# A change to a kernel

A Trainium2 kernel in raw Bass. Each change is traced through the code before it is run; then its result is given, and at the end why.

## The inputs

From the reference program:

~~~python
D_MODEL = 1024
BATCH = 1
SEQ = 512
DEPTH = 1
DEC_BATCH = 8
DEC_SEQ = 8
PAST_LEN = 1024
PAGE_SIZE = 128
SSM_WIDTH = D_MODEL // 2
SSM_GROUP = 16
SSM_GROUPS = SSM_WIDTH // SSM_GROUP
SSM_STATE = 64
N_HEADS = 8
N_KV_HEADS = 2
Q_PER_KV = N_HEADS // N_KV_HEADS
HEAD_DIM = 64
ATTN_WIDTH = N_HEADS * HEAD_DIM
KV_WIDTH = N_KV_HEADS * HEAD_DIM
WINDOW = 128
ROPE_DIM = HEAD_DIM // 4
ROPE_THETA = 500000.0
SPLITS = [SSM_WIDTH, SSM_WIDTH + ATTN_WIDTH, SSM_WIDTH + ATTN_WIDTH + KV_WIDTH,
          SSM_WIDTH + ATTN_WIDTH + 2 * KV_WIDTH, SSM_WIDTH + ATTN_WIDTH + 2 * KV_WIDTH + D_MODEL]
IN_WIDTH = SSM_WIDTH + ATTN_WIDTH + 2 * KV_WIDTH + 2 * D_MODEL
PEER_HEADS = 8
PEER_KEYS = 128
PEER_EXPERTS = PEER_KEYS * PEER_KEYS
PEER_KEY_DIM = 128
PEER_HALF = PEER_KEY_DIM // 2
PEER_TOPK = 16
PEER_BLOCK = 128
ALPHA = (2.0 * DEPTH) ** 0.25
BETA = (8.0 * DEPTH) ** -0.25
LN_EPS = 1e-5
NEG_INF = -1e30
kernel_name = "hybrid_s5_swa_peer_deepnorm_step"
~~~

The reference program's inputs, by name, type and shape:

~~~text
x_prompt: float32 [1, 512, 1024]
x_sample: float32 [8, 8, 1024]
cache_k_win: float32 [1, 8, 128, 2, 64]
cache_v_win: float32 [1, 8, 128, 2, 64]
state_ssm_re: float32 [1, 8, 32, 64]
state_ssm_im: float32 [1, 8, 32, 64]
w_in: float32 [1, 1024, 3328]
b_in: float32 [1, 3328]
ssm_a_re: float32 [1, 32, 64]
ssm_a_im: float32 [1, 32, 64]
ssm_log_dt: float32 [1, 32]
ssm_b_re: float32 [1, 32, 64, 16]
ssm_b_im: float32 [1, 32, 64, 16]
ssm_c_re: float32 [1, 32, 16, 64]
ssm_c_im: float32 [1, 32, 16, 64]
ssm_d: float32 [1, 512]
w_glu: float32 [1, 512, 2048]
b_glu: float32 [1, 2048]
attn_sinks: float32 [1, 8]
w_attn_up: float32 [1, 512, 1024]
w_out: float32 [1, 1024, 1024]
ln1_g: float32 [1, 1024]
ln1_b: float32 [1, 1024]
peer_wq: float32 [1, 1024, 1024]
peer_k1: float32 [1, 8, 128, 64]
peer_k2: float32 [1, 8, 128, 64]
peer_u: float32 [1, 16384, 1024]
peer_v: float32 [1, 16384, 1024]
ln2_g: float32 [1, 1024]
ln2_b: float32 [1, 1024]
~~~

## The kernel

This version passes the check below. Parts that the changes do not touch are left out, as marked.

~~~python
import math
from contextlib import ExitStack
import numpy as np
import concourse.bass as bass
from concourse import mybir
F32, U32 = mybir.dt.float32, mybir.dt.uint32
ALU, ACT = mybir.AluOpType, mybir.ActivationFunctionType
AX = mybir.AxisListType.X
DM, SEQ, NSEQ, STEP, PAST = 1024, 512, 8, 8, 1024
SSM, G, GC, NS = 512, 32, 16, 64
NH, NKV, HD, WIN, ROPE = 8, 2, 64, 128, 16
HP = NH // NKV
NE, KEYS, TOPK, HALF = 16384, 128, 16, 64
TOK = NSEQ * STEP + SEQ
CH = TOK // STEP
GP = G // 2
KT = DM // 128
ALPHA, EPS, NEG = 2.0 ** 0.25, 1e-5, -1e30
TILES = [(0, 64)] + [(64 + 128 * j, 128) for j in range(4)]
GROUPS = [[1, 0], [2, 3, 4]]
COLS = [(0, 192), (192, 384)]
FIRST = 24
# ... lines 23 to 29 stand in the diff
NQ = 128 + 64 + 128
STEP_SLOTS = 4
ACT_LAG, GATE_LAG, DIAG_LAG, ADD_LAG = 5, 9, 10, 13
# ... lines 33 to 45 stand in the diff
          ("sinkp", NH), ("sinks", NKV), ("iota", TOPK), ("bqkv", 768)]
SM, _c = {}, 0
for _n, _w in _SMALL:
    SM[_n] = (_c, _c + _w)
    _c += _w
SMC = _c
def n_slots(t):
    return 64 if t == 0 else 128
# ... lines 54 to 60 stand in the diff
         ("s", 0, 1), ("gates", 0, 4), ("gates", 0, 5), ("pv", 0, 1), ("gates", 0, 6), ("gates", 0, 7), ("y", 0), ("y", 1), ("ht",)]
    s += [("merge", 0, m) for m in range(8)]
    s += [("wo", 1), ("wo", 0), ("xt", 1), ("xt", 0)] + [("wq", 0, h) for h in range(4)] + [("sc", 1, 0)]
# ... lines 64 to 71 stand in the diff
    for n, (j, kv) in enumerate(parts):
        mix.append([("pv", j, kv)] + ([("s", *parts[n + 1])] if n + 1 < len(parts) else []) + ([("gates", 1, n)] if n < AHEAD else []))
    for m in range(8):
        mix += [[("gates", 1, m)]] if m >= AHEAD else []
# ... lines 76 to 88 stand in the diff
    for n in range(1, 4):
        mix[wq + n].append(("top", 3, n))
    q = 0
    def spread(entries, until):
        nonlocal q
        out, first, at, total = [], q, 0, sum(SPAN[item[0]] for entry in entries for item in entry)
        for entry in entries:
            while q < until and (q - first) * total <= at * (until - first):
                out += slot_items(q)
                q += 1
            out += entry
            at += sum(SPAN[item[0]] for item in entry)
        while q < until:
            out += slot_items(q)
            q += 1
        return out
    s += spread(mix, SLOTS_MIX)
    chunks = [[("tr", 0, 0), ("tr", 0, 1), ("tr", 1, 0), ("tr", 1, 1)]]
# ... lines 107 to 130 stand in the diff
    s += [("m", 0), ("m", 1)]
    for c in range(CHUNKS):
        s += [("m", c + 2)] if c + 2 < AHEAD_CHUNKS else []
        s += [("tr", c + 3, 0)] if AHEAD_CHUNKS <= c + 3 < CHUNKS else []
        s += [("h", c + 2)] if AHEAD_CHUNKS <= c + 2 < CHUNKS else []
        while q < end and (q - first) * total <= at * (end - first):
            s += slot_items(q)
            q += 1
        s += [("tr", c + 3, 1)] if AHEAD_CHUNKS <= c + 3 < CHUNKS else []
        s.append(("v", c))
        at += spans[c]
    assert q == end
    return s + [("final", t) for t in DENSE]
# ... lines 144 to 196 left out
class Plan:
    def __init__(self):
        self.items = schedule()
        self.filled, self.drained, self.before, self.bank = {}, {}, {}, {}
        self.passed, self.index, self.pieces, self.stream, self.last_use = {}, {}, [], [], {}
        scores = self.items.index(("sc", ORDER[0], 0))
        scores_read = 0
        last, n, counts, turn, kinds = {}, 0, {"D": 0, "A": 0, "S": 0, "V": 0}, 0, {}
        for at, item in enumerate(self.items):
            kinds[item[0]] = kinds.get(item[0], 0) + 1
            self.index[item] = kinds[item[0]]
            for key, who, pieces in item_jobs(item):
                if key[0] == "po":
                    bank = 6 + key[2]
                elif key[0] in ("tr", "h"):
                    early = key[1] < AHEAD_CHUNKS
# ... lines 213 to 239 left out
def hybrid_step(nc, io):
# ... lines 241 to 248 left out
    all_gates = nc.dram_tensor("gates_of_all_experts", (NE * DT, 1), F32, kind="Internal").ap()
    acts_out = nc.dram_tensor("early_activations", (AHEAD_CHUNKS, 128, DT), F32, kind="Internal").ap()
    ctx = ExitStack()
    with ctx:
        def sb(name, shape, dt=F32):
            return ctx.enter_context(nc.sbuf_tensor(name, shape, dt))
        def sem(name):
            return ctx.enter_context(nc.semaphore(name))
        wring = sb("wring", [128, PIECES, 1024])
        small = sb("small", [128, SMC])
        xT = sb("xT", [128, KT, TOK])
        hgT = sb("hgT", [128, 4, TOK])
# ... lines 261 to 264 left out
        stat = sb("stat", [128, 80])
# ... lines 266 to 276 left out
        def view(at, *dims):
            v = R[:, at:at + math.prod(dims)]
            if len(dims) == 2:
                v = v.rearrange("p (a b) -> p a b", a=dims[0])
            if len(dims) == 3:
                v = v.rearrange("p (a b c) -> p a b c", a=dims[0], b=dims[1])
            if len(dims) == 4:
                v = v.rearrange("p (a b c d) -> p a b c d", a=dims[0], b=dims[1], c=dims[2])
            return v
# ... lines 286 to 299 left out
        early = hgT[:, :, :].rearrange("p a b -> p (a b)")
        zt = [early[:, 0:768]] + [view(a, 768) for a in (30240, 23936, 24704, 25472)]
        qs = early[:, 768:1024].rearrange("p (b n) -> p b n", b=NSEQ)
        qTg = [early[:, 1024:1536].rearrange("p (h n) -> p h n", h=4), view(26240, 4, 384)]
# ... lines 304 to 313 left out
        q2P0 = view(23296, NH, WIN)
        q2B = [view(31488, 384)] + [wring[:, 2 * ((h - 1) // 2), 384 * ((h - 1) % 2):384 * ((h - 1) % 2) + 384] for h in range(1, NH)]
        def q2T(t, h):
            if t > 1:
                return q2B[h][:, rel(t):rel(t) + TILES[t][1]]
            return q2P0[:, h, :] if t else hgT[:, h // 2, 64 * (h % 2):64 * (h % 2) + 64]
# ... lines 320 to 332 stand in the diff
        diag = small[:, SM["bb"][0]:SM["cc"][1]].rearrange("p (a b) -> p a b", a=DIAGS)
        cand = view(13056, TOPK, TOPK)
        eq = view(13056, NH * TOPK // 2, TOPK)
        acc = view(14080, DM)
        scr = view(2048, 256)
        v16, i16f = view(2304, 2, NH, TOPK), view(2560, 2, NH, TOPK)
        top = view(2816, NH, TOPK)
        posf, ef = view(2944, 2, NH * TOPK), view(3200, 2, NH * TOPK)
        gts, gtf = view(3456, 2, 128), view(3712, 64)
        hdot, hact, aact = view(3776, 2, 128), view(4032, 2, 128), view(4288, 2, 128)
        i16 = view(4544, 2, NH, TOPK).bitcast(U32)
        pos = view(4800, NH, TOPK).bitcast(U32)
        pos2 = view(4928, 2, NH * TOPK).bitcast(U32)
        idx, idxf = view(5184, 2, 128).bitcast(U32), view(5440, 64).bitcast(U32)
        bank = [ctx.enter_context(nc.psum_tensor(f"bank{i}", [128, 512], F32)) for i in range(8)]
        filled = sem("bank_filled")
        drained = {"D": sem("bank_drained_by_vector"), "A": sem("bank_drained_by_scalar"), "S": sem("scores_read_by_vector"),
                   "V": sem("dense_sums_read_by_vector")}
        w_here = [sem(f"weights_in_slot{i}") for i in range(PIECES)]
        small_in, xT_in, caches_in, x_in, ln_in = (sem(n) for n in ("small_in", "xT_in", "caches_in", "x_in", "ln_in"))
        tables_in = sem("ssm_parameters_in")
        xT2_in, x2_in, ln2_in = sem("xT2_in"), sem("x2_in"), sem("ln2_in")
        vstep, astep, pstep = sem("vector_step"), sem("scalar_step"), sem("gpsimd_step")
        tables_ready = sem("ssm_tables_ready")
        toep_zero = sem("toeplitz_zeroed")
        kernel_ready = sem("impulse_response_ready")
        toep_in = sem("toeplitz_placed")
        states_ready, later_states = sem("chunk_states_ready"), sem("later_chunk_states_ready")
# ... lines 361 to 366 stand in the diff
        var_s, std_s = sem("variance_ready"), sem("deviation_ready")
        x1_s = sem("x1_tile_ready")
        sc_s, sce_s = sem("top_scores_ready"), sem("top_exponentials_ready")
# ... lines 370 to 375 stand in the diff
        h_in = [sem(f"early_activations_in{i}") for i in range(2)]
        dense_s = sem("dense_activations_ready")
        g_u = [sem(f"u_rows_in{i}") for i in range(len(ring_u))]
        g_v = [sem(f"v_rows_in{i}") for i in range(len(ring_v))]
        dots, v_used, v_used_d = sem("u_dot_done"), sem("v_rows_used"), sem("v_rows_used_by_vector")
        act_s, a_s, diag_s = sem("gelu_ready"), sem("activation_ready"), sem("diagonal_ready")
        y_s, y_out = sem("y_tile_ready"), sem("y_stored")
        kv_out, ssm_out, win_out = sem("kv_stored"), sem("ssm_stored"), sem("cached_window_stored")
        block = ctx.enter_context(nc.Block())
        def wait_item(eng, item):
            f, d, a, sc = plan.passed[item]
            eng.wait_ge(filled, f)
            eng.wait_ge(drained["D"], d)
            eng.wait_ge(drained["A"], a)
            if sc:
                eng.wait_ge(drained["S"], sc)
        def group(t):
            return int(t > 1)
        def set_of(t):
            return GATHER.index(t) % 2
        def gates_of(t):
            return gd[DENSE.index(t)] if t in DENSE else gts[:, set_of(t), :]
# ... lines 398 to 400 left out
        by_dve = [sum(on_dve[:q + 1]) for q in range(NQ)]
        by_pe = [q + 1 - by_dve[q] for q in range(NQ)]
        class Ring:
            def __init__(self, sizes):
                self.place, self.nth, self.before, holds = [], [], [], {}
                for q in range(NQ):
                    part, first = (0, 0) if q < SLOTS_MIX else (1, SLOTS_MIX)
# ... lines 408 to 415 left out
        def load_gates(eng, g):
            eng.dma_start(gates[g % 2], all_gates.rearrange("(c p t) one -> p c (t one)", p=128, t=DT)[:, GROUP * g:GROUP * g + GROUP, :]).then_inc(
# ... lines 418 to 421 left out
        def _(sp):
            xv = io["xT"].rearrange("(k p) n -> p k n", p=128)
            sp.dma_start(xT[:, :, 0:192], xv[:, :, 0:192]).then_inc(xT_in, 16)
            for i, p in enumerate(pieces):
                if i == 1:
                    sp.dma_start(xT[:, :, 192:TOK], xv[:, :, 192:TOK]).then_inc(xT2_in, 16)
                if before_in_slot[p]:
                    sp.wait_ge(filled, plan.filled[plan.last_use[before_in_slot[p]]])
                if p == (1, "wo", 0):
                    wait_item(sp, ("merge", 1, AHEAD - 1))
# ... lines 432 to 435 left out
                if p[0] in ("du", "dv"):
                    c = p[1]
                    sp.dma_start(wring[:, slot_of[p], :], io["pu" if p[0] == "du" else "pv"][128 * c:128 * c + 128, :]).then_inc(w_here[slot_of[p]], 16)
                else:
                    sp.dma_start(wring[:, slot_of[p], :], io["w"][i]).then_inc(w_here[slot_of[p]], 16)
                if p[0] == "dv" and p[1] == 0:
                    for k in range(2):
                        sp.wait_ge(g_out[k], 16 * NH * TOPK)
# ... lines 444 to 452 left out
        def _(pool):
# ... lines 454 to 485 left out
            nc.gpsimd.tensor_tensor(st1, H[:, :, :, 0:NSEQ], a8[:, 0].unsqueeze(3).broadcast_to([128, 2, GP, NSEQ]), ALU.mult).then_inc(pstep, 1)
            nc.gpsimd.tensor_tensor(st2, H[:, 1::-1, :, 0:NSEQ], a8[:, 1].unsqueeze(3).broadcast_to([128, 2, GP, NSEQ]),
# ... lines 488 to 497 left out
            wait_item(pool, ("merge", 0, 7))
# ... lines 499 to 503 left out
            def u_row(q):
# ... lines 505 to 507 left out
                elif k == 0 or k == 64:
                    pool.wait_ge(idx_s, 2 * SELECT.index(tile_of(q)) + (2 if k else 1))
                if u_at.before[q] is not None:
                    pool.wait_ge(dots, u_at.before[q] + 1)
                elif q >= SLOTS_MIX:
                    wait_item(pool, ("wo", 4))
                pool.indirect_dma_start(ring_u[u_at.place[q]], None, io["pu"],
                                        bass.IndirectOffsetOnAxis(ind[:, k:k + 1], 0)).then_inc(g_u[u_at.place[q]], 16)
            def v_row(q):
                k, ind = place(q)
# ... lines 518 to 534 stand in the diff
                if item[0] == "slot":
                    q = item[1]
                    if q == 0:
                        for n in range(U_PLACES[0]):
                            u_row(n)
                    if 0 <= q - V_LAG < NQ:
                        v_row(q - V_LAG)
                    for n in [q + U_PLACES[0]] if q < SLOTS_MIX - U_PLACES[0] else range(SLOTS_MIX, SLOTS_MIX + U_PLACES[1] - U_PLACES[0] + 1) if \
                            q == SLOTS_MIX - U_PLACES[0] else [q + U_PLACES[1]]:
# ... lines 544 to 546 left out
        def _(pe):
# ... lines 548 to 558 left out
            mm, tr = nc.tensor.matmul, nc.tensor.transpose
# ... lines 560 to 646 left out
            def do_turn(t):
                tn = TILES[t][1]
                pe.wait_ge(roped, plan.index[("qkv", t)])
# ... lines 650 to 654 left out
                tr(b[:, 0:tn], zt[t][0:tn, 512:640], ident[0:tn, 0:tn]).then_inc(filled, 1)
# ... lines 656 to 667 left out
            def do_pvs():
                PT = PTg[0]
                pe.wait_ge(probs, 1)
# ... lines 671 to 687 left out
            def do_s(j, kv):
# ... lines 689 to 698 left out
            def do_pv(j, kv):
                P, PT = Pg[group(j + 1)], PTg[group(j + 1)]
                pe.wait_ge(probs, 1 + plan.index[("s", j, kv)])
# ... lines 702 to 727 left out
            def do_merge(g, m):
# ... lines 729 to 733 left out
            def do_wo(t):
# ... lines 735 to 742 left out
            def do_xt(t):
                tn = TILES[t][1]
                pe.wait_ge(x1_s, plan.index[("wo", t)])
# ... lines 746 to 751 left out
            def do_wq(g, h):
# ... lines 753 to 809 left out
            def do_fold_sum():
                pe.wait_ge(v_used_d, by_dve[191])
                for hf in range(2):
                    b = enter(("po", 0, hf))
                    mm(b[0:64, :], s("fold"), acc[:, 512 * hf:512 * hf + 512], start=True, stop=True).then_inc(filled, 1)
# ... lines 815 to 822 left out
        def _(dve):
            V = nc.vector
            steps = [0]
            def step(ins):
                steps[0] += 1
                ins.then_inc(vstep, 1)
                dve.wait_ge(vstep, steps[0])
# ... lines 830 to 844 left out
            def do_tables():
# ... lines 846 to 889 left out
                def outer(out0, out1, x, powers, hf, n, sign):
                    g = slice(8 * hf, 8 * hf + 8)
                    t1, t2 = T1[:, :, 0:n, :], T2[:, :, 0:n, :]
                    X = [x[:, r, g, :].unsqueeze(2).broadcast_to([128, 8, n, GC]) for r in range(2)]
# ... lines 894 to 909 left out
                step(V.tensor_copy(H[:, :, :, 0:NSEQ], s("h0", 2, GP, NSEQ)))
# ... lines 911 to 944 left out
            def do_qkv(t):
# ... lines 946 to 954 left out
                cos, sin = (rope[0:tn, t, r, :].unsqueeze(1).broadcast_to([tn, 10, 8]) for r in range(2))
# ... lines 956 to 958 left out
                step(V.tensor_tensor(rt[0:tn, 3], lo, sin, ALU.mult))
                step(V.tensor_tensor(lo, rt[0:tn, 0], rt[0:tn, 1], ALU.subtract))
                V.tensor_tensor(hi, rt[0:tn, 2], rt[0:tn, 3], ALU.add).then_inc(roped, 1)
                dve.wait_ge(roped, plan.index[("qkv", t)])
            def softmax(n, scores, sink, width, st):
                mx, ex, sm, rs = (stat[:, 8 * i:8 * i + width] for i in range(4))
# ... lines 965 to 977 stand in the diff
                    for hf in range(2):
                        b = full(("ss", kv, hf))
                        drain(("ss", kv, hf), V.scalar_tensor_tensor(out=Psm[:, 2 * kv + hf, :], in0=b[:, 0:WIN + 64], scalar=HD ** -0.5,
                                                                     in1=masks[:, hf, :], op0=ALU.mult, op1=ALU.add))
                sk = stat[:, 60:64]
                step(V.tensor_copy(sk.rearrange("p (a b) -> p a b", a=2), s("sinks").unsqueeze(2).broadcast_to([128, 2, 2])))
                softmax(1, Psm, sk, 4, WIN + 64)
            def do_pvs():
                b = full(("so",))
                for kv in range(2):
                    rows = slice(64 * kv, 64 * kv + 64)
# ... lines 989 to 991 left out
            def do_s(j, kv):
                n, P = plan.index[("s", j, kv)], Pg[group(j + 1)]
                for hf in range(2):
                    b = full(("s", j, kv, hf))
                    if hf == 0:
                        prev = plan.items[:plan.items.index(("s", j, kv))]
                        dve.wait_ge(filled, max(plan.filled[k] for k in (("spn",), *[("pt", *i[1:], 1) for i in prev if i[0] == "pv"])))
                    o = P[:, 2 * hf:2 * hf + 2, :]
                    if j == 0:
                        step(V.memset(o[:, :, 0:128], NEG))
                        drain(("s", j, kv, hf), V.scalar_tensor_tensor(
                            out=o[:, :, 128:256], in0=b[:, :].rearrange("p (a n) -> p a n", a=2)[:, :, 128:256], scalar=HD ** -0.5,
                            in1=maskp[:, 128:256].unsqueeze(1).broadcast_to([128, 2, 128]), op0=ALU.mult, op1=ALU.add))
                    else:
                        drain(("s", j, kv, hf), V.scalar_tensor_tensor(
                            out=o, in0=b[:, :].rearrange("p (a n) -> p a n", a=2), scalar=HD ** -0.5,
                            in1=maskp.unsqueeze(1).broadcast_to([128, 2, 256]), op0=ALU.mult, op1=ALU.add))
                softmax(1 + n, P, s("sinkp")[:, 4 * kv:4 * kv + 4], 4, 2 * WIN)
            def do_pv(j, kv):
# ... lines 1011 to 1014 left out
            def do_merge(g, m):
                cn = COLS[g][1]
                if g and m == 0:
                    wait_item(dve, ("pv", 3, 1))
# ... lines 1019 to 1030 left out
            def layer_norm(out, r, tn, ln):
                norms[0] += 1
                st, mv = stat[0:tn, 64:76], stat[0:tn, 76:78]
# ... lines 1034 to 1036 left out
                V.tensor_scalar(stat[0:tn, 78:79], mv[:, 1:2], EPS, None, ALU.add).then_inc(var_s, 1)
# ... lines 1038 to 1042 left out
            def do_wo(t):
# ... lines 1044 to 1046 left out
                for hf in range(2):
                    b = full(("wo", t, hf))
                    half = slice(512 * hf, 512 * hf + 512)
                    drain(("wo", t, hf), V.scalar_tensor_tensor(out=x1[t][0:tn, half], in0=x1[t][0:tn, half], scalar=ALPHA,
                                                                in1=b[0:tn, :], op0=ALU.mult, op1=ALU.add))
                layer_norm(x1[t][0:tn, :], x1[t][0:tn, :], tn, ln1).then_inc(x1_s, 1)
                dve.wait_ge(x1_s, plan.index[("wo", t)])
            def do_wq(g, h):
                if g and h % 2:
                    b = full(("wq", g, h))
                    drain(("wq", g, h), V.tensor_copy(q2B[h], b[:, 0:COLS[g][1]]))
            def top_keys(t, h):
# ... lines 1059 to 1066 left out
                sc = [full(("sc", t, side, h // 4))[0:tn, 128 * (h % 4):128 * (h % 4) + 128] for side in sides]
# ... lines 1068 to 1075 left out
                for side in sides:
                    ins = V.match_replace(out=left[side], in_to_replace=va[side], in_values=sc[side], imm_value=-3.0e38)
                    if h % 4 == 3:
                        ins.then_inc(drained["S"], 1)
# ... lines 1080 to 1082 left out
                for side in sides:
                    if h % 4 == 3:
                        dve.wait_ge(drained["S"], plan.drained[("sc", t, side, h // 4)][1])
# ... lines 1086 to 1103 left out
            def do_choose(t, part):
                n, tn = SELECT.index(t), TILES[t][1]
                heads, half = slice(4 * part, 4 * part + 4), slice(64 * part, 64 * part + 64)
                if t == DENSE[0] and part == 0:
# ... lines 1108 to 1111 left out
                    step(V.tensor_reduce(column[0], scr[:, 128:256], AX, ALU.add))
# ... lines 1113 to 1115 left out
                V.tensor_tensor(gt, top[0:tn, heads], top[0:tn, heads, 0:1].broadcast_to([tn, NH // 2, TOPK]), ALU.subtract).then_inc(sc_s, 1)
# ... lines 1117 to 1120 left out
                for side in range(2):
                    of_heads = eq[0:tn].rearrange("p (h k) a -> p h k a", h=NH // 2)
                    step(V.tensor_tensor(eq[0:tn], posf[0:tn, side, half].unsqueeze(2).broadcast_to([tn, 64, TOPK]),
                                         s("iota")[0:tn].unsqueeze(1).broadcast_to([tn, 64, TOPK]), ALU.is_equal))
                    step(V.tensor_tensor(of_heads, of_heads, i16f[0:tn, side, heads].unsqueeze(2).broadcast_to(
                                         [tn, NH // 2, TOPK, TOPK]), ALU.mult))
                    step(V.tensor_reduce(ef[0:tn, side, half], eq[0:tn], AX, ALU.add))
                step(V.scalar_tensor_tensor(out=ef[0:tn, 0, half], in0=ef[0:tn, 0, half], scalar=float(KEYS), in1=ef[0:tn, 1, half],
                                            op0=ALU.mult, op1=ALU.add))
                if t in DENSE:
                    j = DENSE.index(t)
                    step(V.scalar_tensor_tensor(out=ef[:, 0, half], in0=ef[:, 0, half], scalar=float(DT), in1=column[j].broadcast_to([128, 64]),
                                                op0=ALU.mult, op1=ALU.add))
                    if j == 0 and part == 0:
                        wait_item(dve, ("wq", 0, 7))
                    step(V.tensor_copy(goes[j][:, half], ef[:, 0, half]))
                else:
                    step(V.tensor_copy(idx[0:tn, set_of(t), half], ef[0:tn, 0, half]))
                dve.wait_ge(sce_s, 2 * n + part + 1)
                sm, rs = stat[0:tn, 20:24], stat[0:tn, 28:32]
                step(V.tensor_reduce(sm, gt, AX, ALU.add))
# ... lines 1142 to 1147 stand in the diff
                t = tile_of(STEP_SLOTS * c)
                n, k = set_of(t), STEP_SLOTS * c - SLOT_BASE[t]
                gt = gtf if t == 0 else gts[:, n, :]
                dve.wait_ge(act_s, c + 1)
                k = slice(k, k + STEP_SLOTS)
                V.tensor_tensor(aact[:, n, k], hact[:, n, k], gt[:, k], ALU.mult).then_inc(a_s, 1)
            def add_row(q):
# ... lines 1155 to 1160 left out
                if q == SLOT_BASE[t] or by_dve[q] == 1:
# ... lines 1162 to 1165 left out
                    V.tensor_scalar(acc, ring_v[v_at.place[q]], aact[:, n, k:k + 1], None, ALU.mult).then_inc(v_used_d, 1)
                else:
                    V.scalar_tensor_tensor(out=acc, in0=ring_v[v_at.place[q]], scalar=aact[:, n, k:k + 1], in1=acc,
                                           op0=ALU.mult, op1=ALU.add).then_inc(v_used_d, 1)
            def dot(q):
# ... lines 1171 to 1175 left out
                V.tensor_tensor_reduce(out=ring_u[u_at.place[q]], in0=ring_u[u_at.place[q]], in1=x1[t], scale=1.0, scalar=0.0,
# ... lines 1177 to 1184 left out
            def activations(c, of):
# ... lines 1186 to 1189 left out
                V.tensor_tensor(A[c % 4], of, gates[g % 2][:, c % GROUP, :], ALU.mult).then_inc(dense_s, 1)
# ... lines 1191 to 1194 left out
            def do_h(c):
                if c >= AHEAD_CHUNKS:
                    dve.wait_ge(drained["A"], plan.drained[("h", c)][1])
                    activations(c, hg[c % 3])
            def do_final(t):
# ... lines 1200 to 1204 left out
                else:
                    for hf in range(2):
                        half = slice(512 * hf, 512 * hf + 512)
                        key = ("va", t, hf) if t in DENSE else ("po", t, hf)
                        dve.wait_ge(filled, plan.filled[("v", CHUNKS - 1) if t in DENSE else key])
                        drain(key, V.scalar_tensor_tensor(out=x1[t][0:tn, half], in0=x1[t][0:tn, half], scalar=ALPHA,
# ... lines 1211 to 1217 stand in the diff
                if item[0] in here:
                    here[item[0]](*item[1:])
        @block.scalar
        def _(act):
            S = nc.scalar
            steps = [0]
            def step(ins):
                steps[0] += 1
                ins.then_inc(astep, 1)
                act.wait_ge(astep, steps[0])
# ... lines 1228 to 1234 left out
            def copy(out, in_):
                return S.activation(out, in_, ACT.Copy)
            def do_tables():
                cut = SM["cc"][1]
                act.dma_start(small[:, 0:cut], io["small"][:, 0:cut]).then_inc(tables_in, 16)
                act.dma_start(small[:, cut:SMC], io["small"][:, cut:SMC]).then_inc(small_in, 16)
                act.wait_ge(tables_in, 16)
                step(S.activation(cx[:, 7, 0, :], s("ldt"), ACT.Exp))
            def do_u():
                for c, (c0, cn) in enumerate(COLS):
                    for m in range(4):
                        b = full(("u", c, m))
                        drain(("u", c, m), S.activation(uT[:, m, c0:c0 + cn], b[:, 0:cn], ACT.Identity, bias=s("bu")[:, m:m + 1]))
            def do_ut():
                act.wait_ge(zeros_s, 1)
                for i in range(8):
                    act.dma_start(all_gates.rearrange("(i p n t) one -> i p n (t one)", i=8, p=128, t=DT)[i],
                                  zeros.unsqueeze(1).broadcast_to([128, 16, DT])).then_inc(zeroed, 16)
# ... lines 1253 to 1276 left out
            def do_y(par):
                act.wait_ge(toep_in, 16 * STEP)
                for i in range(4):
                    b = full(("y", par, i))
                    drain(("y", par, i), S.activation(y_tok[0:CH, :, 8 * i + par:8 * i + par + 7:2, :].rearrange("p j g c -> p g j c"),
                                                      b[0:CH, :].rearrange("p (g j c) -> p g j c", g=4, j=STEP), ACT.Gelu))
            def do_ht():
                wait_item(act, ("pv", 0, 1))
                act.wait_ge(kv_out, 32)
                hg_view = hgT[:, :, :].rearrange("p m (n t) -> p m t n", t=STEP)
# ... lines 1287 to 1290 left out
            def do_turn(t):
# ... lines 1292 to 1301 left out
                if t == 4:
                    act.wait_ge(roped, plan.index[("qkv", t)])
                    act.dma_start(io["kwp"], zt[4][:, 512:640]).then_inc(kv_out, 16)
                    act.dma_start(io["vwp"], zt[4][:, 640:768]).then_inc(kv_out, 16)
                if t == 0:
                    act.wait_ge(roped, plan.index[("qkv", t)])
                    for o, c in (("kws", 512), ("vws", 640)):
# ... lines 1309 to 1316 stand in the diff
                PT = PTg[0]
                b = full(("spc",))
                drain(("spc",), copy(PT[:, 0].rearrange("p a b -> p (a b)"), b[:, :]))
                b = full(("spn",))
                drain(("spn",), copy(PT[0:64, 1].rearrange("p a b -> p (a b)"), b[0:64, :]))
            def do_s(j, kv):
                exponentials(1 + plan.index[("s", j, kv)], Pg[group(j + 1)], 4)
            def do_pv(j, kv):
                n, PT = plan.items.index(("pv", j, kv)), PTg[group(j + 1)]
                act.wait_ge(filled, max(plan.filled[k] for k in (("so",), *[("o", *i[1:]) for i in plan.items[:n] if i[0] == "pv"])))
# ... lines 1327 to 1329 left out
            def do_gates(g, m):
                if m == 0:
                    wait_item(act, ("ht",) if g else ("ws",))
                if g and m == AHEAD:
                    wait_item(act, ("pv", 3, 1))
# ... lines 1335 to 1337 left out
                for i, what in enumerate(("gs", "ga")):
                    b = full((what, g, m))
                    to = sg[:, i, m] if g == 0 else sgB[:, m, i] if m < AHEAD else gateg[1][:, m % 2, i]
                    drain((what, g, m), S.activation(to, b[:, 0:COLS[g][1]], ACT.Sigmoid, bias=s("b" + what)[:, m:m + 1]))
            def do_merge(g, m):
                if m == 0:
                    wait_item(act, ("pv", 3, 1) if g else ("pv", 0, 1))
# ... lines 1345 to 1349 left out
                drain(("gb", g, m), S.activation(gateg[g][:, m % 2, 2 if g else 0], b[:, 0:COLS[g][1]], ACT.Sigmoid,
                                                 bias=s("bglu")[:, 8 + m:9 + m]))
            norms = [0]
            def deviation(tn):
                norms[0] += 1
                act.wait_ge(var_s, norms[0])
                S.activation(stat[0:tn, 79:80], stat[0:tn, 78:79], ACT.Sqrt).then_inc(std_s, 1)
            def do_wo(t):
                deviation(TILES[t][1])
            def do_xt(t):
                t0, tn = TILES[t]
                for hf in range(2):
                    b = full(("xt", t, hf))
                    drain(("xt", t, hf), copy(xT[:, 4 * hf:4 * hf + 4, t0:t0 + tn], b[:, :].rearrange("p (k n) -> p k n", k=4)[:, :, 0:tn]))
            def do_wq(g, h):
                if h % 2 == 0 or g == 0:
                    if h == 0:
                        wait_item(act, ("wo", GROUPS[g][-1]))
# ... lines 1368 to 1370 left out
                    drain(("wq", g, h), copy(q2B[h] if g else q2T(1, h), b[:, 0:COLS[g][1]] if g else b[:, 64:192]))
            def do_choose(t, part):
                n, tn = SELECT.index(t), TILES[t][1]
                half = slice(64 * part, 64 * part + 64)
                act.wait_ge(sc_s, 2 * n + part + 1)
                S.activation(gates_of(t)[0:tn, half], gates_of(t)[0:tn, half], ACT.Exp).then_inc(sce_s, 1)
            def do_fold():
                n = set_of(0)
                act.wait_ge(idx_s, 2 * SELECT.index(0) + 2)
# ... lines 1380 to 1384 left out
            def do_slot(q):
                j = q - ACT_LAG
                if 0 <= j < NQ and j % STEP_SLOTS == 0:
# ... lines 1388 to 1390 left out
                    S.activation(hact[:, n, k], hdot[:, n, k], ACT.Gelu).then_inc(act_s, 1)
                j = q - DIAG_LAG
                if 0 <= j < NQ and not on_dve[j]:
# ... lines 1394 to 1397 left out
                    S.activation(diag[:, d % DIAGS, :], ident, ACT.Copy, scale=aact[:, set_of(tile_of(j)), j:j + 1]).then_inc(diag_s, 1)
            def do_tr(c, hf):
                b = full(("tr", c, hf))
                drain(("tr", c, hf), copy(UT[c % (3 if c < AHEAD_CHUNKS else 2)][:, 4 * hf:4 * hf + 4, :], b[:, :].rearrange("p (k n) -> p k n", k=4)))
            def do_h(c):
# ... lines 1403 to 1407 left out
                drain(("h", c), S.activation(hg[c % 3], b[:, 0:DT], ACT.Gelu))
                if c < AHEAD_CHUNKS:
                    act.dma_start(acts_out[c], hg[c % 3]).then_inc(h_out[c % 3], 16)
            def do_final(t):
                t0, tn = TILES[t]
                deviation(tn)
                act.wait_ge(y_s, [1, 0, 2, *DENSE].index(t) + 1)
# ... lines 1415 to 1426 left out
def packed_inputs(I):
# ... lines 1428 to 1431 left out
    wu, wq, wkv, wgs, wga = np.split(w_in, [512, 1024, 1280, 2304], axis=1)
    bu, bq, bkv, bgs, bga = np.split(b_in, [512, 1024, 1280, 2304])
    wq = wq.reshape(DM, NH, HD)[:, order].reshape(DM, 512)
    bq = bq.reshape(NH, HD)[order].reshape(512)
    kmaj = lambda w: w.reshape(-1, 128, w.shape[1]).transpose(1, 0, 2)
    wu, wq, wkv, wgs, wga = (kmaj(w) for w in (wu, wq, wkv, wgs, wga))
    glu, up = kmaj(f("w_glu")), kmaj(f("w_attn_up").reshape(NH, HD, DM)[order].reshape(512, DM))
    wo, wpq = kmaj(f("w_out")), kmaj(f("peer_wq"))
# ... lines 1440 to 1460 left out
    for hf in range(2):
        b, st = 4 * hf + row // 32, row % 8
# ... lines 1463 to 1471 left out
    parts = {
# ... lines 1473 to 1483 left out
    small = np.concatenate([np.ascontiguousarray(parts[n]).reshape(128, wd) for n, wd in _SMALL], 1)
# ... lines 1485 to 1509 left out
~~~

## The check

Each version is built for the chip and then run in the instruction-level simulator with its race detector on. The run must end, and the outputs must be finite and agree with the reference within bounds. A version can fail by a data race, a semaphore race, a deadlock, NaN or inf, wrong values, a read of memory that it has not written, or a refusal by the build. The simulator fills memory that was never written with NaN and refuses most reads of bytes that still belong to an earlier tile. The race detector takes semaphore waits and drains, with what follows from them, as order. Queue order serves between TensorE's matmuls and transposes, except in the row-tile case below; on another engine it does not order a compute instruction's write after an earlier compute instruction's read, whatever the distance. It also counts as data races, when nothing orders them, two engines on one PSUM bank and 32-partition quadrant, reads included; two matmuls from different row tiles of one tiling mode into one bank and quadrant; and two Pool instructions in which different Q7 cores both read or both write the same 16 partitions, the cores being counted from each operand's start partition. A wait on an engine's compute instruction covers its earlier compute instructions. Most reads of SBUF or PSUM bytes last written under another tensor's name are refused, padding included.

## Change 1, to the kernel above

~~~diff
--- before.py
+++ after.py
@@ -23,7 +23,7 @@
 ORDER = [1, 0, 2, 3, 4]
 PIECES = 8
 GATHER, DENSE = [1, 0, 2], [3, 4]
-SELECT = [1, 0, 3, 4, 2]
+SELECT = [1, 3, 0, 4, 2]
 DT, D0 = 128 * len(DENSE), 320
 CHUNKS = NE // 128
 SLOT_BASE = {1: 0, 0: 128, 2: 192}
@@ -33,13 +33,13 @@
 V_LAG = 9
 DIAGS = 8
 GROUP = 4
-U_PLACES, V_PLACES = (4, 6), (5, 7)
+U_PLACES, V_PLACES = (4, 6), (5, 6)
 TABLE_SLOTS = [1, 3, 5, 7]
 AHEAD_CHUNKS = 96
 AHEAD = 4
-SLOTS_MIX, SLOTS_SELECT = 92, 108
+SLOTS_MIX, SLOTS_FOLD, SLOTS_SELECT = 88, 32, 76
 SPAN = {"qkv": 11, "turn": 2, "s": 9, "pv": 4, "gates": 10, "merge": 8, "wo": 14, "xt": 1, "wq": 5, "sc": 1, "top": 7, "choose": 10,
-        "scatter": 0, "fold": 1, "tr": 0, "h": 0}
+        "scatter": 0, "sum": 12, "fold": 1, "tr": 0, "h": 0}
 _SMALL = [("bu", 4), ("ident", 128), ("fold", 64), ("are", GP), ("aim", GP), ("ldt", GP), ("bb", 2 * GP * GC),
           ("cc", 2 * GP * GC), ("k12", NH * KEYS), ("maskp", 2 * WIN),
           ("h0", 2 * GP * NSEQ), ("dskip", G * GC), ("masks", 2 * (WIN + 64)), ("rope", 5 * ROPE), ("bgs", 8), ("bga", 8), ("bglu", 16),
@@ -54,7 +54,7 @@
 def tile_of(q):
     return 1 if q < 128 else 0 if q < 192 else 2
 def weighed_by_vector(q):
-    return q >= 128 or q % 4 != 0
+    return q >= 128 or q % 2 == 1
 def schedule():
     s = [("tables",), ("u",), ("ut",), ("uc",), ("qkv", 0), ("qkv", 1), ("turn", 0), ("turn", 1), ("wt",), ("k",), ("ws",),
          ("rec",), ("ss",), ("gates", 0, 0), ("gates", 0, 1), ("pvs",), ("s", 0, 0), ("gates", 0, 2), ("gates", 0, 3), ("pv", 0, 0),
@@ -64,8 +64,8 @@
     s += [("wq", 0, h) for h in range(4, 8)]
     s += [("top", 1, h) for h in range(4)] + [("sc", 1, 1), ("choose", 1, 0)]
     def selection(t):
-        return [[("top", t, 0)]] + [[("top", t, h)] for h in (1, 2, 3)] + [[("sc", t, 1), ("choose", t, 0)]] + \
-            [[("top", t, h)] for h in range(4, 8)] + [[("choose", t, 1)]]
+        return [[("top", t, 0)]] + [[("top", t, h)] for h in (1, 2, 3)] + [[("sc", t, 1), ("choose", t, 0)] + [("sum", t, 0)] * (t in DENSE)] + \
+            [[("top", t, h)] for h in range(4, 8)] + [[("choose", t, 1)] + [("sum", t, 1)] * (t in DENSE)]
     first = [[("top", 1, h)] for h in range(4, 8)] + [[("choose", 1, 1)]]
     mix = [[("qkv", 2)], [("qkv", 3)], [("qkv", 4)], [("turn", 2), ("turn", 3), ("turn", 4), ("s", 1, 0)]]
     parts = [(j, kv) for j in range(1, 4) for kv in range(2)]
@@ -76,13 +76,6 @@
         mix += [[("merge", 1, m)]]
     mix += [[("wo", 2)], [("wo", 3), ("xt", 2)], [("wo", 4), ("xt", 3)], [("xt", 4), ("wq", 1, 0)]]
     mix += [[("wq", 1, h)] for h in range(1, 8)]
-    fold = selection(0)
-    fold[0].insert(0, ("sc", 0, 0))
-    fold[9].append(("fold",))
-    for entry in mix:
-        if entry[0][0] == "gates" or (entry[0][0] == "merge" and entry[0][2] >= 2):
-            entry += fold.pop(0) if fold else []
-    assert not fold
     mix = [(first.pop(0) if first else []) + entry for entry in mix]
     wq = len(mix) - 4
     mix[wq] += [("sc", 3, 0), ("top", 3, 0)]
@@ -107,24 +100,26 @@
     for c in range(AHEAD_CHUNKS):
         chunks.append([("tr", c + 2, 0), ("h", c), ("tr", c + 2, 1)] if c + 2 < AHEAD_CHUNKS else [("h", c)])
     select = []
-    for t, nxt in ((3, 4), (4, 2), (2, None)):
-        part = selection(t)
-        if t == 3:
-            part = part[4:]
+    for t, nxt in ((3, 0), (0, 4), (4, 2), (2, None)):
+        part = selection(t)[4 if t == 3 else 0:]
+        if t == 0:
+            part[-1].append(("fold",))
         if nxt is not None:
             part[-1].insert(0, ("sc", nxt, 0))
         select += part
+    ready = {(3, 0): 1, (3, 1): 6, (4, 0): 21, (4, 1): 26}
     parts = [("scatter", t, h, i) for t in DENSE for h in range(NH) for i in range(4)]
-    for n in range(2, 26):
-        for k in range(3):
-            if parts and (n >= 1 + 5 * (parts[0][2] // 4) + 10 * DENSE.index(parts[0][1]) + 1):
+    for n in range(1, 36):
+        for k in range(2 if n < 26 else 3):
+            if parts and n >= ready[parts[0][1], parts[0][2] // 4]:
                 select[n].append(parts.pop(0))
     assert not parts
     for n, entry in enumerate(select):
         take = -(-len(chunks) // (len(select) - n))
         entry += [x for chunk in chunks[:take] for x in chunk]
         chunks = chunks[take:]
-    s += spread(select, SLOTS_MIX + SLOTS_SELECT)
+    s += spread(select[:16], SLOTS_MIX + SLOTS_FOLD)
+    s += spread(select[16:], SLOTS_MIX + SLOTS_FOLD + SLOTS_SELECT)
     first, end, at = q, NQ + ADD_LAG, 0
     spans = [2.9 if c < AHEAD_CHUNKS else 10 for c in range(CHUNKS)]
     total = sum(spans) - 25
@@ -320,13 +315,14 @@
         ln1, ln2 = view(11008, 2, DM), view(18176, 2, DM)
         x1 = [view(a, DM) for a in (0, 1024, 15104, 16128, 17152)]
         ring_u = [view(a, DM) for a in (5888, 6912, 7936, 8960, 27392, 28416)]
-        ring_v = [view(a, DM) for a in (9984, 20224, 21248, 22272)] + [small[:, SM["h0"][0]:SM["h0"][0] + DM], view(29440, DM), early[:, 768:768 + DM]]
+        ring_v = [view(a, DM) for a in (9984, 20224, 21248, 22272)] + [small[:, SM["h0"][0]:SM["h0"][0] + DM], view(29440, DM)]
         gd = [view(5504 + 128 * i, 128) for i in range(2)]
         goes = [xT[:, i, 0:128].bitcast(U32) for i in range(2)]
+        summed = [xT[:, 2 + i, 0:128] for i in range(2)]
         zeros = fin[:, :, :, :].rearrange("p a b c -> p (a b c)")[:, 0:256]
         column = [stat[:, 40 + i:41 + i] for i in range(2)]
         UT = [view(a, KT, 128) for a in (11008, 12032, 30464)]
-        hg = [early[:, DT * i:DT * i + DT] for i in range(3)]
+        hg = [hgT[:, i, 192:192 + DT] for i in range(3)]
         A = [disc[:, DT * i:DT * i + DT] for i in range(4)]
         gates = [view(23296 + GROUP * DT * i, GROUP, DT) for i in range(2)]
         acts = [view(25344 + GROUP * DT * i, GROUP, DT) for i in range(2)]
@@ -361,6 +357,7 @@
         roped = sem("rotary_done")
         scored = sem("scores_masked")
         expd_s = sem("exponentials_ready")
+        inverse_s = sem("inverse_sums_ready")
         probs = sem("probabilities_ready")
         sig = sem("gates_ready")
         merged = sem("merged_part_ready")
@@ -370,6 +367,7 @@
         idx_s = sem("expert_indices_ready")
         fold_in = sem("folded_sample_in")
         zeros_s, zeroed = sem("zeros_ready"), sem("gates_zeroed")
+        sums_s = sem("gates_summed_over_heads")
         g_out = [sem(f"gates_scattered{i}") for i in range(2)]
         g_in = [sem(f"gates_in{i}") for i in range(2)]
         h_out = [sem(f"early_activations_stored{i}") for i in range(3)]
@@ -518,17 +516,17 @@
                 if v_at.before[q] is not None:
                     wait_v_used(pool, v_at.before[q])
                 elif q >= SLOTS_MIX:
-                    wait_item(pool, ("sc", 0, 1))
+                    wait_item(pool, ("wo", 4))
                 pool.indirect_dma_start(ring_v[v_at.place[q]], None, io["pv"],
                                         bass.IndirectOffsetOnAxis(ind[:, k:k + 1], 0)).then_inc(g_v[v_at.place[q]], 16)
             def scatter(t, h, i):
                 j = DENSE.index(t)
-                pool.wait_ge(idx_s, 2 * SELECT.index(t) + 1 + h // 4)
+                pool.wait_ge(sums_s, 2 * j + 1 + h // 4)
                 if h and i == 0:
                     pool.wait_ge(g_out[j], 16 * TOPK * h)
                 for k in range(TOPK * h + 4 * i, TOPK * h + 4 * i + 4):
-                    pool.indirect_dma_start(all_gates, bass.IndirectOffsetOnAxis(goes[j][:, k:k + 1], 0), gd[j][:, k:k + 1], None,
-                                            compute_op=ALU.add).then_inc(g_out[j], 16)
+                    pool.indirect_dma_start(all_gates, bass.IndirectOffsetOnAxis(goes[j][:, k:k + 1], 0), summed[j][:, k:k + 1], None).then_inc(
+                        g_out[j], 16)
             for item in plan.items:
                 if item[0] == "scatter":
                     scatter(*item[1:])
@@ -965,13 +963,12 @@
                 step(V.tensor_reduce(mx, scores, AX, ALU.max))
                 step(V.tensor_tensor(mx, mx, sink, ALU.max))
                 step(V.tensor_tensor(ex, sink, mx, ALU.subtract))
-                V.tensor_tensor(scores, scores, mx.unsqueeze(2).broadcast_to([128, width, st]), ALU.subtract).then_inc(scored, 1)
+                V.tensor_scalar(mx, mx, -1.0, None, ALU.mult).then_inc(scored, 1)
                 dve.wait_ge(expd_s, n)
                 step(V.tensor_reduce(sm, scores, AX, ALU.add))
                 step(V.tensor_tensor(sm, sm, ex, ALU.add))
-                step(V.reciprocal(rs, sm))
-                V.tensor_tensor(scores, scores, rs.unsqueeze(2).broadcast_to([128, width, st]), ALU.mult).then_inc(probs, 1)
-                dve.wait_ge(probs, n)
+                V.reciprocal(rs, sm).then_inc(inverse_s, 1)
+                dve.wait_ge(inverse_s, n)
             masks, maskp = s("masks", 2, WIN + 64), s("maskp")
             def do_ss():
                 for kv in range(2):
@@ -1142,6 +1139,27 @@
                 step(V.reciprocal(rs, sm))
                 V.tensor_tensor(gt, gt, rs.unsqueeze(2).broadcast_to([tn, NH // 2, TOPK]), ALU.mult).then_inc(idx_s, 1)
                 dve.wait_ge(idx_s, 2 * n + part + 1)
+            def do_sum(t, part):
+                j, x = DENSE.index(t), ef[:, 0, :]
+                total = scr[:, 0:TOPK]
+                for h in range(4 * part, 4 * part + 4):
+                    own, n = slice(TOPK * h, TOPK * h + TOPK), TOPK * h
+                    if h == 0:
+                        step(V.tensor_copy(summed[j][:, own], gd[j][:, own]))
+                        continue
+                    some = TOPK if h <= 4 else TOPK // 2
+                    for k in range(0, TOPK, some):
+                        same = eq.rearrange("p a b -> p (a b)")[:, 0:some * n].rearrange("p (a b) -> p a b", a=some)
+                        mine = x[:, TOPK * h + k:TOPK * h + k + some]
+                        step(V.tensor_tensor(same, mine.unsqueeze(2).broadcast_to([128, some, n]), x[:, 0:n].unsqueeze(1).broadcast_to([128, some, n]),
+                                             ALU.is_equal))
+                        step(V.tensor_tensor(same, same, gd[j][:, 0:n].unsqueeze(1).broadcast_to([128, some, n]), ALU.mult))
+                        step(V.tensor_reduce(total[:, k:k + some], same, AX, ALU.add))
+                    last = V.tensor_tensor(summed[j][:, own], gd[j][:, own], total, ALU.add)
+                    if h % 4 < 3:
+                        step(last)
+                last.then_inc(sums_s, 1)
+                dve.wait_ge(sums_s, 2 * j + part + 1)
             def do_top(t, h):
                 top_keys(t, h)
             def gated(c):
@@ -1211,7 +1229,7 @@
                                                           in1=bank[plan.bank[key]][0:tn, :], op0=ALU.mult, op1=ALU.add))
                 layer_norm(x1[t][0:tn, :], x1[t][0:tn, :], tn, ln2).then_inc(y_s, 1)
             here = {"tables": do_tables, "wt": do_wt, "k": do_k, "ws": do_ws, "rec": do_rec, "qkv": do_qkv, "ss": do_ss, "pvs": do_pvs,
-                    "s": do_s, "pv": do_pv, "merge": do_merge, "wo": do_wo, "wq": do_wq, "top": do_top, "choose": do_choose,
+                    "s": do_s, "pv": do_pv, "merge": do_merge, "wo": do_wo, "wq": do_wq, "top": do_top, "choose": do_choose, "sum": do_sum,
                     "slot": do_slot, "h": do_h, "m": do_m,
                     "final": do_final}
             for item in plan.items:
@@ -1309,8 +1327,15 @@
                         act.dma_start(io[o][:, WIN - STEP:WIN, :], zt[0][0:64, c:c + 128]).then_inc(kv_out, 16)
             def exponentials(n, scores, width):
                 act.wait_ge(scored, n)
-                step(S.activation(stat[:, 8:8 + width], stat[:, 8:8 + width], ACT.Exp))
-                S.activation(scores, scores, ACT.Exp).then_inc(expd_s, 1)
+                S.activation(stat[:, 8:8 + width], stat[:, 8:8 + width], ACT.Exp)
+                for i in range(width):
+                    last = S.activation(scores[:, i, :], scores[:, i, :], ACT.Exp, bias=stat[:, i:i + 1])
+                last.then_inc(expd_s, 1)
+                act.wait_ge(expd_s, n)
+                act.wait_ge(inverse_s, n)
+                for i in range(width):
+                    last = S.activation(scores[:, i, :], scores[:, i, :], ACT.Copy, scale=stat[:, 24 + i:25 + i])
+                last.then_inc(probs, 1)
             def do_ss():
                 exponentials(1, Psm, 4)
             def do_pvs():
~~~

### Trace

1. The diff, hunk by hunk.
- `SELECT` becomes [1,3,0,4,2]; it indexes the `sc_s`, `sce_s` and `idx_s` waits.
- `V_PLACES` becomes (5,6), `SLOTS_MIX` 88, `SLOTS_FOLD` 32, `SLOTS_SELECT` 76; a "sum" span appears.
- `weighed_by_vector`: odd rows instead of q%4≠0.
- `schedule`: sums added after dense chooses, tile 0's selection moved out of `mix`, scatters re-placed, two `spread` calls.
- Views: last `ring_v` place dropped, `summed` in xT planes 2 and 3, `hg` in hgT columns 192:448.
- Semaphores `inverse_s` and `sums_s`.
- Pool: `v_row` first-use wait is ("wo",4); `scatter` writes `summed` plainly after `sums_s`.
- Vector: `softmax` negates the maximum and gives the inverse; `do_sum` is new.
- Scalar: `exponentials` takes bias and scale and raises `probs`.

2. Order of selections. `first` carries choose(1,1) in mix entries 0 to 4. `select` has 6 entries for tile 3 (0–5), 10 for tile 0 (6–15), 10 for tile 4 (16–25) and 10 for tile 2 (26–35). Chooses run 1,3,0,4,2, which matches `SELECT`: tile 0 raises `idx_s` to 5 and 6, and `do_fold` waits for 2·2+2=6. The counts agree.

3. Could Pool block before a choose that Vector cannot reach? `u_row(128)` goes out at slot 122, since n=q+6. `select[:16]` ends with fold, and its spread stops at q=120, so fold precedes slot 122. `u_row(192)` goes out at slot 186. The second spread has total 4·7+23+28+23+28+11+28+10=179; before choose(2,0) `at` is 130, and 130·76/179=55.2, so slots up to 175 precede it. Slot 186 follows. No cycle.

4. The ring handover at 88. Slots below 84 issue rows up to 87; slot 84 issues 88, 89, 90; slot 85 issues 91. If the hidden `Ring` counts places from each part's start, row 91 waits for dot 87 at Vector slot 87, whose u row went out at slot 83. v row 88 at slot 97 would wait for row 85, added at slot 98, whose v row went out at slot 94. Neither closes a loop. In steady state row s−9 waits for row s−15, added at slot s−2.

5. Does the ("wo",4) wait cover less than ("sc",0,1)? The old item stood among the gates and merges of `mix`, before ("wo",4), so the new wait passes later counts. The place that lay over tile 0's queries, early[768:1792], is gone. Place 5 at 29440 is unchanged. Slot 84 falls after ("wo",4): roughly 328 of 413 span units precede that entry, which is about slot 69.

6. Lifetime of tile 0's queries. `q2T(0,h)` is hgT plane h//2, columns 0:128. It now lives until sc(0,1) in entry 10, beside chunks `h`. `hg[i]` is hgT[:, i, 192:448], within 576 columns and disjoint from 0:128. Its bytes earlier held group 1 columns; Scalar writes `hg` after `full(("h",c))`, and TensorE's merge reads were issued before that fill. A wait on the fill covers them.

7. Scatter positions. Sums stand in entries 0, 5, 20, 25; ready is 1, 6, 21, 26. Two parts per entry: (3,0) fills n=1..8, (3,1) n=9..16, (4,0) ten parts in n=21..25 and six in 26 and 27, (4,1) 28 to 33. `assert not parts` holds. Each j receives 8·16·16=2048 on `g_out`, SP's awaited value.

8. `do_sum`. `sums_s` takes 1,2,3,4 in order, and scatter waits for 2j+1+h//4. For h=1, `same` is 16×16; for h=4, 16·64=1024, exactly `eq`; for h=7, 8·112=896. `eq` ends at 14080, where `acc` begins. `ef[:,0,:]` holds expert·256+column, below 2^22, so `is_equal` is exact in the fp32 the Trainium skill's VectorE page gives. Part 1 still finds half 0, since choose(t,1) writes only its own half. Every dependent instruction is stepped, and the h%4==3 addition raises `sums_s`.

9. Who owns `summed`? xT planes 2 and 3, columns 0:128, were TensorE input for wq(0); choose(3,0) has `wait_item(dve, ("wq", 0, 7))` before sum(3,0). The dense inputs start at D0=320. Writer and reader both use xT.

10. Values without accumulate. Each head's write carries its own gate plus equal earlier ones; `pool.wait_ge(g_out[j], 16 * TOPK * h)` orders heads, so the last writer leaves the full sum. Within one head experts are distinct, and columns differ by token and by tile. The Trainium skill's DMA page says nothing orders two DMAs but the completion semaphore, and that wait is present where addresses can repeat.

11. `softmax`. mx, ex, sm, rs sit at stat 0, 8, 16, 24. ex is stepped before mx is negated and `scored` raised. Scalar then exponentiates ex and each row with bias −mx; `expd_s` on the last covers the ex write too. Vector sums, inverts, raises `inverse_s`; Scalar waits for both `expd_s` and `inverse_s` before rewriting scores by Copy with an AP scale, the form `diag` uses. Masked entries, −1e30−mx, stay finite.

12. The removed `dve.wait_ge(probs, n)`: does Vector's next write hit rs or scores still in use? Its next rs write follows `expd_s` n+1, raised by Scalar after the Copies. `do_s` writes P after `filled` of spn or earlier pt, and TensorE transposes only after `probs`. choose uses stat 20:24 and 28:32, not 24:28. `probs` now has a single raiser. Nothing remains open.

13. Weighing by odd rows. by_dve[1]=1 starts `acc` at q=1; rows 0,2,…,126 go to TensorE. The TensorE slot code is in left-out lines; `by_pe` and `by_dve` follow `on_dve`. The printed lines show no clash.

14. Weighing. The riskiest new access is Scalar's in-place scaling of scores with rs, closed by `act.wait_ge(inverse_s, n)` and the later `expd_s` wait. Next is the plain scatter, closed by the `g_out` wait per head. No step found a fault, so the forecast is a pass, with residual risk in the unprinted TensorE slot and bank planning.

Verdict before the run: it passes the check (chance of passing: 79 in 100).

### Result

The version passed the check.

## Why change 1 passed

A near version deadlocked:

~~~text
DeadlockException: Deadlock detected!
simulate(): machine quiescent with 14 timeline(s) still parked — deadlock:
  Core 0: PE waits for PL, PL waits for PE.
  Core 0: PE is stuck at I-7532 (Matmult, kernel.py:780): v_rows_in6 (Sem170) is 0 and must be >= 16. PL I-2197 (DMACopy, kernel.py:520) would add 16, but comes 9 instructions after I-2182, where PL is stuck; 32 more instructions would add to it.
  Core 0: PL is stuck at I-2182 (EventSemaphore, just before kernel.py:520): bank_filled (Sem100) is 339 and must be >= 350. PE I-7539 (Matmult, kernel.py:792) would add 1, but comes 6 instructions after I-7532, where PE is stuck; 443 more instructions would add to it.
[cut]
~~~

From that version to this one:

~~~diff
--- before.py
+++ after.py
@@ -34,5 +34,5 @@
 DIAGS = 8
 GROUP = 4
-U_PLACES, V_PLACES = (4, 6), (5, 7)
+U_PLACES, V_PLACES = (4, 6), (5, 6)
 TABLE_SLOTS = [1, 3, 5, 7]
 AHEAD_CHUNKS = 96
@@ -316,5 +316,5 @@
         x1 = [view(a, DM) for a in (0, 1024, 15104, 16128, 17152)]
         ring_u = [view(a, DM) for a in (5888, 6912, 7936, 8960, 27392, 28416)]
-        ring_v = [view(a, DM) for a in (9984, 20224, 21248, 22272)] + [small[:, SM["h0"][0]:SM["h0"][0] + DM], view(29440, DM), early[:, 768:768 + DM]]
+        ring_v = [view(a, DM) for a in (9984, 20224, 21248, 22272)] + [small[:, SM["h0"][0]:SM["h0"][0] + DM], view(29440, DM)]
         gd = [view(5504 + 128 * i, 128) for i in range(2)]
         goes = [xT[:, i, 0:128].bitcast(U32) for i in range(2)]
@@ -323,5 +323,5 @@
         column = [stat[:, 40 + i:41 + i] for i in range(2)]
         UT = [view(a, KT, 128) for a in (11008, 12032, 30464)]
-        hg = [early[:, DT * i:DT * i + DT] for i in range(3)]
+        hg = [hgT[:, i, 192:192 + DT] for i in range(3)]
         A = [disc[:, DT * i:DT * i + DT] for i in range(4)]
         gates = [view(23296 + GROUP * DT * i, GROUP, DT) for i in range(2)]
@@ -517,5 +517,5 @@
                     wait_v_used(pool, v_at.before[q])
                 elif q >= SLOTS_MIX:
-                    wait_item(pool, ("sc", 0, 1))
+                    wait_item(pool, ("wo", 4))
                 pool.indirect_dma_start(ring_v[v_at.place[q]], None, io["pv"],
                                         bass.IndirectOffsetOnAxis(ind[:, k:k + 1], 0)).then_inc(g_v[v_at.place[q]], 16)
~~~

The place where it could most easily break is Pool's first use of a new row place after slot 88. Part 1 has places that part 0 lacks, so those rows have no earlier holder and take the `elif q >= SLOTS_MIX` branch. With places counted from the part's start (likely; that line is left out), place 5 is row 93, issued at slot 102, and place 6 is row 94, at slot 103.

The near version waited there for `("sc", 0, 1)`. This change moved that item to entry 10 of `select[:16]`: span 102 of 153 precedes it, and 102·32/153 = 21.3, so slots up to 109 come before it. Row 94 is even, so TensorE weighs it, likely at slot 94 + 13 = 107. Its message shows this cycle: PE waits for `v_rows_in6`, while PL waits for `bank_filled` 350 at 339, fills that PE issues only later.

The passing version waits for `("wo", 4)`, near slot 69 (328·88/413 = 69.9), well before slot 102. The wait can be that early because place 6, `early[:, 768:768 + DM]`, is gone: it overlapped tile 0's queries, which live until `("sc", 0, 1)`. The deciding rule comes from the code and the message: each engine issues its items in plan order, so a wait must not name an item behind work that needs what the waiter supplies only behind that wait.

On a chip. No chip run of this version is shown, and a pass in the simulator leaves that open.

The trace in hindsight. The forecast was right. Step 5 decided it, in part: it saw the dropped place and put `("wo", 4)` near slot 69, but compared it with where `("sc", 0, 1)` used to stand, not with its new place after slot 109, and never asked whether a Pool wait on that item would close a cycle with TensorE. Steps 3 and 4 checked Pool cycles through index and reuse waits only. Step 14 ranked Scalar's rescale and the scatter as riskiest instead. The pass settles, for the simulator only, the doubts left open about TensorE's slot code in steps 13 and 14, bank planning in step 14 and the `Ring` in step 4, whose deciding lines are left out.

To carry over. When a change moves an item later in a shared plan, find every wait that names it and compare, in slots, the item's new place with when the item's own engine first needs what the waiter supplies behind that wait.
